# A change to a kernel

A Trainium2 kernel in raw Bass. Each change is traced through the code before it is run; then its result is given, and at the end why.

## The inputs

From the reference program:

~~~python
D_MODEL = 1024
BATCH = 1
SEQ = 256
DEPTH = 1
DEC_BATCH = 8
DEC_SEQ = 1
PAST_LEN = 2048
PAGE_SIZE = 128
EPS = 1e-6
GDN_HEADS = 8
GDN_DK = 128
GDN_DV = 128
CONV_W = 4
GDN_CHUNK = 64
MLA_HEADS = 8
Q_LORA = 512
KV_LORA = 512
NOPE_DIM = 128
ROPE_DIM = 64
V_DIM = 128
ROPE_THETA = 10000.0
Q_BLOCK = 128
MLA_SCALE = (NOPE_DIM + ROPE_DIM) ** -0.5
D_FF = 4 * D_MODEL
QKV_WIDTH = GDN_HEADS * (2 * GDN_DK + GDN_DV)
Z_WIDTH = GDN_HEADS * GDN_DV
LATENT_WIDTH = KV_LORA + ROPE_DIM
GATE_WIDTH = 2 * D_MODEL
OFF_Z = QKV_WIDTH
OFF_BETA = OFF_Z + Z_WIDTH
OFF_DECAY = OFF_BETA + GDN_HEADS
OFF_QDOWN = OFF_DECAY + GDN_HEADS
OFF_KVDOWN = OFF_QDOWN + Q_LORA
OFF_GATES = OFF_KVDOWN + LATENT_WIDTH
IN_WIDTH = OFF_GATES + GATE_WIDTH
IN_SPLITS = (OFF_Z, OFF_BETA, OFF_DECAY, OFF_QDOWN, OFF_KVDOWN, OFF_GATES)
kernel_name = 'hybrid_gdn_mla_gated_decoder_step'
~~~

The reference program's inputs, by name, type and shape:

~~~text
x_prompt: float32 [1, 256, 1024]
x_sample: float32 [8, 1, 1024]
cache_mla: float32 [1, 160, 128, 576]
state_gdn: float32 [1, 8, 8, 128, 128]
state_conv: float32 [1, 8, 3, 3072]
page_table: int32 [8, 16]
norm_mix: float32 [1, 1024]
w_in: float32 [1, 1024, 7248]
conv_w: float32 [1, 4, 3072]
a_log: float32 [1, 8]
dt_bias: float32 [1, 8]
gdn_norm: float32 [1, 128]
q_a_norm: float32 [1, 512]
w_uq: float32 [1, 512, 1536]
kv_a_norm: float32 [1, 512]
w_uk: float32 [1, 512, 1024]
w_uv: float32 [1, 512, 1024]
q_norm_nope: float32 [1, 128]
q_norm_rope: float32 [1, 64]
k_norm_nope: float32 [1, 128]
k_norm_rope: float32 [1, 64]
w_ya: float32 [1, 1024, 1024]
w_yb: float32 [1, 1024, 1024]
w_o: float32 [1, 1024, 1024]
norm_mlp: float32 [1, 1024]
w_up: float32 [1, 1024, 4096]
w_down: float32 [1, 4096, 1024]
~~~

## The kernel

This version passes the check below. Parts that the changes do not touch are left out, as marked.

~~~python
from contextlib import ExitStack
import numpy as np
import concourse.bass as bass
from concourse import mybir
F32 = mybir.dt.float32
F32R = mybir.dt.float32r
I32 = mybir.dt.int32
ALU = mybir.AluOpType
ACT = mybir.ActivationFunctionType
AX = mybir.AxisListType.X
RMAX = bass.bass_isa.ReduceOp.max
P = 128
D = 1024
TP = 256
NS = 8
T = TP + NS
KC = D // P
H = 8
EPS = 1e-6
SCALE = (128 + 64) ** -0.5
LAT = 512
ROPE = 64
LW = LAT + ROPE
PAST = 2048
PAGE = 128
PAGES = PAST // PAGE
NT = NS * PAGES
NG = NT // 4
OFF_BETA = 4096
OFF_QDOWN = OFF_BETA + 16
OFF_KV = OFF_QDOWN + 512
OFF_ROPE = OFF_KV + LAT
OFF_GATES = OFF_KV + LW
CONVW = 4
FF = 4 * D
CH = 128
LEVELS = 7
_at = 0
def _col(n):
    global _at
    a = _at
    _at += n
    return slice(a, _at)
C_ID, C_BD, C_ROT, C_ONE = _col(P), _col(P), _col(P), _col(P)
C_COS, C_SIN = _col(T), _col(T)
C_INCL, C_STRICT = _col(P), _col(P)
C_LVL = [_col(P) for _ in range(LEVELS)]
C_NEG = _col(3 * P)
C_ZW = _col(32)
C_ZP = _col(16)
C_RSC = _col(1)
C_RSG = _col(1)
C_ALL = _at
def constants():
# ... lines 55 to 63 left out
    c[:, C_COS] = np.tile(np.cos(ang).T, (4, 1))
    c[:, C_SIN] = np.tile(np.sin(ang).T, (4, 1))
# ... lines 66 to 79 left out
PR_CONV, PR_MIX, PR_QA, PR_KVA, PR_MLP, PR_GDN, PR_QN, PR_KN, PR_QR, PR_KR, PR_ALL = 0, 96, 104, 108, 112, 120, 121, 122, 123, 124, 125
SIDE = (["params", "x_sum", "kv_sum", "rope_raw", "decay_raw", "kr_sum", "qd_sum", "kr_rot", "nope_rows", "rope_rows"]
        + [f"nope{h}" for h in range(16)] + [f"rope{p}" for p in range(4)] + [f"rot{p}" for p in range(4)]
        + [f"row{k}" for k in range(6)])
SIDE_A = (["bg0", "bg1"] + [f"br{h}" for h in range(H)] + [f"gr{h}" for h in range(H)] + ["l2rows"] + [f"l2b{c}" for c in range(16)]
# ... lines 85 to 93 left out
SIDE_B = [f"rw{g}" for g in range(6)] + [f"cs{g}" for g in range(6)] + [f"vt{g}" for g in range(4)]
def a_count(name):
    return SIDE_A.index(name) + 1
def b_count(name):
    return SIDE_B.index(name) + 1
def side(name):
    return SIDE.index(name) + 1
FRONT_DONE = [("qeff_ready", 3), ("snew_ready", 1), ("yb_read", H), ("rows_out", 32)]
def build(nc, I, O):
    C_in, ctx = I["consts"], ExitStack()
    with ctx:
        sems = {}
        def S(name):
            if name not in sems:
                sems[name] = ctx.enter_context(nc.semaphore(name))
            return sems[name]
        taken = {}
        def place(name, shape, dt, off):
            off = (off + 31) // 32 * 32
            n = int(np.prod(shape[1:])) * 4
            taken[name] = (off, off + n)
            with ExitStack() as scope:
                if off:
                    scope.enter_context(nc.sbuf_tensor(f"below_{name}", [P, off // 4], F32))
                buffer = scope.enter_context(nc.sbuf_tensor(name, shape, dt))
            return buffer, off + n
# ... lines 120 to 127 left out
        qeff, o = place("qeff", [P, NS, 5, H], F32, o)
# ... lines 129 to 135 left out
        PERSIST = o
        ukh, o = place("ukh", [P, 4, D], F32R, o)
        ukl, o = place("ukl", [P, 4, D], F32R, o)
        ATT = o
# ... lines 140 to 146 left out
        QH = o
# ... lines 148 to 151 left out
        XN = o
# ... lines 153 to 199 left out
        LT = o
# ... lines 201 to 207 left out
        PROJ = o
# ... lines 209 to 227 left out
        x2n, _ = place("x2n", [P, KC, T], F32, taken["mT"][0])
        rel, o = place("rel", [P, 2, 4, T], F32, o)
        hsq, o = place("hsq", [P, 4, T], F32, o)
        ytok, o = place("ytok", [P, 3, D], F32, o)
        assert o <= 212800, o
        Hl, o = place("Hl", [P, 32, T], F32R, taken["yb"][0])
        assert o <= ATT
        o = ATT
        craw, o = place("craw", [P, 8, LW], F32, o)
        cTh, o = place("cTh", [P, 5, 512], F32R, o)
        cTl, o = place("cTl", [P, 5, 512], F32R, o)
        nath, o = place("nath", [P, 2, 4, 512], F32R, o)
        natl, o = place("natl", [P, 2, 4, 512], F32R, o)
        ksq, o = place("ksq", [P, 2, D], F32, o)
        qst, o = place("qst", [P, 5, P], F32R, o)
        pst, o = place("pst", [P, 2, 4, P], F32R, o)
        kss, o = place("kss", [P, 2, 4, H], F32, o)
        rk, o = place("rk", [P, 2, 4, H], F32, o)
        ssc, o = place("ssc", [P, 2, 4, H], F32, o)
        smax, o = place("smax", [P, 4, H], F32, o)
        pex, o = place("pex", [P, 2, 4, H], F32, o)
        mhalf, o = place("mhalf", [P, 4, H], F32, o)
        ssb, o = place("ssb", [48, 512], F32, o)
        sparts, o = place("sparts", [P, 4, 2, H], F32, o)
        pvs, o = place("pvs", [16, 512], F32, o)
        mall, o = place("mall", [P, NG, H], F32, o)
        lall, o = place("lall", [P, NG, H], F32, o)
        accT, o = place("accT", [P, NG, 4, H], F32, o)
        wall, o = place("wall", [P, NG, H], F32, o)
        mfin, o = place("mfin", [P, 3, NS, H], F32, o)
        lfin, o = place("lfin", [P, 2, NS, H], F32, o)
        gate, o = place("gate", [1, 1], F32, o)
# ... lines 260 to 264 left out
        ps = ctx.enter_context(nc.psum_tensor("ps", [P, 8, 512], F32))
# ... lines 266 to 281 left out
        NF = len(front)
        NP = NF
        NM = NP + 24
        QP = KC + 32
        QM = QP + 48
        wya, wyb, wo, wup, wdn = (I[n][0].rearrange("(c p) n -> p c n", p=P) for n in ("w_ya", "w_yb", "w_o", "w_up", "w_down"))
        UK = 4
        landed = []
        tot = [0] * 4
        for n, parts in enumerate(front):
            tot[n % 4] += 16 * len(parts)
            landed.append(tot[n % 4])
        landed_end = list(tot)
        def landed_later(ns, r):
            return landed_end[ns % 4] + 16 * ((ns - NF) // 4 + 1) + 16 * r
        def hi_of(n):
            return ukh[:, :, (n - UK) * 512:(n - UK + 1) * 512] if n in (UK, UK + 1) else wh[:, n % 2]
        def lo_of(n):
            return ukl[:, :, (n - UK) * 512:(n - UK + 1) * 512] if n in (UK, UK + 1) else wl[:, n % 2]
        trp = ps[:, 4:6, :].rearrange("p b n -> p (b n)")[:, 0:640].rearrange("p (c n) -> p c n", c=5)
        stp = ps[:, 6, 0:256].rearrange("p (t n) -> p t n", t=4)
        pvt = ps[:, 7, 0:64].rearrange("p (c n) -> p c n", c=4)
        def n_par(u):
            return u % 2
        def kps(u):
            return ps[:, 2 * (u % 2):2 * (u % 2) + 2, :]
        def b_bank(k):
            return ps[:, 4 + k % 4] if k < 12 else ps[:, k % 4]
        SPREAD = [SIDE_A[4 * k:min(4 * k + 4, SIDE_A.index("l2rows"))] for k in range(5)]
        def wait(eng, name, value):
            if not isinstance(value, int) or value > 0:
                eng.wait_ge(S(name), value)
        block = ctx.enter_context(nc.Block())
        @block.sync
        def _(sp):
# ... lines 317 to 338 left out
            def page(u, n):
                pg = sp.value_load(ptab[0:1, bass.ds(n, 1)] if not isinstance(n, int) else ptab[0:1, n:n + 1], min_val=0, max_val=I["cache_mla"].shape[1] - 1)
                sp.dma_start(craw[:, u, :], I["cache_mla"][0][bass.ds(pg, 1), :, :].rearrange("o p n -> p (o n)")).then_inc(S(f"page_landed{u}"), 16)
# ... lines 342 to 346 left out
            with sp.Fori(0, NT // 8 - 1) as i:
                for u in range(8):
# ... lines 349 to 351 left out
                    page(u, 8 * i + (u + 8))
            sp.wait_ge(S("k_done"), NT)
            sp.wait_ge(S("qk_done"), NG)
            sp.wait_ge(S("nat_hi"), NT)
            sp.wait_ge(S("nat_lo"), NT)
            sp.dma_start(scrow[:], I["state_conv"][0].rearrange("b w n -> (b w) n")).then_inc(S("scrow_landed"), 16)
            def load(ns, r, src):
                sp.wait_ge(S("w_hi"), ns - 3 + 4 * r)
                sp.wait_ge(S("w_lo"), ns - 3 + 4 * r)
                sp.dma_start(wraw[:, ns % 4], src).then_inc(S(f"w_landed{ns % 4}"), 16)
            def load_body(ns, r, w, col):
                for u in range(4):
                    load(ns + u, r, w[:, 4 * (u % 2):4 * (u % 2) + 4, bass.ds(col + 512 * (u // 2), 512)])
# ... lines 365 to 393 left out
        def _(g):
            nc.gpsimd.memset(wmisc[:], 0.0).then_inc(S("wmisc_clear"), 1)
            nc.gpsimd.memset(qeff[0:64, :, 4, :], 0.0).then_inc(S("qeff_clear"), 1)
            g.wait_ge(S("chunk_done"), 4 * NF)
            for c in range(4):
                i = nc.gpsimd.tensor_tensor(ukf[:, c, :], ukh[:, c, :].bitcast(F32), ukl[:, c, :].bitcast(F32), ALU.add)
            i.then_inc(S("ukf_ready"), 1)
            g.wait_ge(S("side_read"), len(SIDE))
            g.dma_start(O["rows_prompt"][0, 0].rearrange("(t p) n -> p t n", p=P), ltok[:, 0:2, :]).then_inc(S("rows_out"), 16)
            g.dma_start(O["rows_sample"][0, :, 0, :], ltok[0:NS, 2, :]).then_inc(S("rows_out"), 16)
            for w, val in FRONT_DONE:
                g.wait_ge(S(w), val)
            nc.gpsimd.memset(qst[:].bitcast(F32), 0.0).then_inc(S("att_clear"), 1)
            nc.gpsimd.memset(pst[:].bitcast(F32), 0.0).then_inc(S("att_clear"), 1)
            nc.gpsimd.memset(mhalf[:], -0.5).then_inc(S("att_clear"), 1)
            g.wait_ge(S("att_clear"), 3)
            def group(gg, y):
                g.wait_ge(S("ms_ready"), gg + 1)
                nc.gpsimd.tensor_tensor(rk[:, y], kss[:, y], mhalf[:], ALU.pow).then_inc(S("rk_ready"), 1)
                g.wait_ge(S("s_ready"), gg + 1)
                nc.gpsimd.tensor_tensor(gate[:], mhalf[0:1, 0, 0:1], mhalf[0:1, 0, 0:1], ALU.add)
                nc.gpsimd.partition_all_reduce(smax[:].rearrange("p t h -> p (t h)"), ssc[:, y].rearrange("p t h -> p (t h)"), P, RMAX).then_inc(S("smax_ready"), 1)
            with g.Fori(0, NG // 2) as i:
                for y in range(2):
                    group(2 * i + y, y)
            g.wait_ge(S("yb_ready"), 1)
            nc.gpsimd.memset(rw[:], 0.0).then_inc(S("rw_clear"), 1)
            def low_part(ns, r):
                g.wait_ge(S("w_hi"), ns + 1 + 4 * r)
                nc.gpsimd.tensor_tensor(wl[:, ns % 2], wraw[:, ns % 4], wh[:, ns % 2].bitcast(F32), ALU.subtract).then_inc(S("w_lo"), 1)
            g.wait_ge(S("w_lo"), NP + 12)
            for k in range(12):
# ... lines 426 to 429 left out
            nc.gpsimd.tensor_copy(T_[:], idb)
            nc.gpsimd.tensor_copy(U_[:], idb).then_inc(S("tu_ready"), 1)
            g.wait_ge(S("dt_exp"), 1)
            g.wait_ge(S("a_read"), a_count("br7"))
            nc.gpsimd.tensor_tensor(lT[:].rearrange("p (h n) i -> p h (n i)", n=2), dt_[:].rearrange("p (h n) i -> p h (n i)", n=2), br[:, :, 0:TP], ALU.mult).then_inc(S("lt_half"), 1)
            g.wait_ge(S("lt_half"), 1)
            nc.gpsimd.tensor_tensor(lT[:], lT[:], consts[:, C_STRICT].unsqueeze(1).to_broadcast([P, 16, CH]), ALU.mult).then_inc(S("lt_half"), 1)
            g.wait_ge(S("b_read"), b_count("vt3"))
            for u in range(16):
                i = nc.gpsimd.tensor_scalar(vt[:, u, :], vt[:, u, :], bg[:, u % 2, u // 2:u // 2 + 1], None, ALU.mult)
            i.then_inc(S("vb_ready"), 1)
            nc.gpsimd.tensor_copy(sm[:, 7].rearrange("p (s h) -> p s h", h=H), br[:, :, TP:T].rearrange("p h s -> p s h")).then_inc(S("beta_sample"), 1)
            g.wait_ge(S("a_read"), a_count("qk3"))
            g.wait_ge(S("eg_ready"), 1)
            nc.gpsimd.tensor_tensor(proj[:, 0:8, 0:TP], proj[:, 0:8, 0:TP], eg[:, :, 0:TP], ALU.mult).then_inc(S("qg_scaled"), 1)
            g.wait_ge(S("a_read"), a_count("urow"))
            for b in range(NS):
                if b >= 2:
                    g.wait_ge(S("a_done"), a_count(f"out{b - 2}_1"))
                nc.gpsimd.tensor_tensor(umask[b % 2][:], urow[:, 1, :].unsqueeze(1).to_broadcast([64, H, P]),
                                        consts[0:64, C_ID.start + 8 * b:C_ID.start + 8 * b + 8].unsqueeze(2).to_broadcast([64, H, P]), ALU.mult).then_inc(S("umask_ready"), 1)
            nc.gpsimd.tensor_copy(Bh[:], yb[:]).then_inc(S("yb_hi"), 1)
            g.wait_ge(S("yb_hi"), 1)
            nc.gpsimd.tensor_tensor(Bl[:], yb[:], Bh[:].bitcast(F32), ALU.subtract).then_inc(S("yb_split"), 1)
            for k in range(4):
                low_part(NM + k, 0)
        @block.scalar
        def _(act):
# ... lines 458 to 470 left out
            def hi(n):
                act.wait_ge(S(f"w_landed{n % 4}"), landed[n])
                before = {0: 0, 1: 0, UK: 1, UK + 1: 1, UK + 2: UK - 1, UK + 3: UK}.get(n, n - 1)
                if before:
                    act.wait_ge(S("chunk_done"), 4 * before)
                nc.scalar.activation(hi_of(n), wraw[:, n % 4], ACT.Copy).then_inc(S("w_hi"), 1)
            def square(out, src, sem):
                nc.scalar.activation(out, src, ACT.Square).then_inc(S(sem), 1)
            def sqrt(rows_, w):
                act.wait_ge(S("side_read"), w)
                nc.scalar.activation(rsq[0:rows_, 1], rsq[0:rows_, 0], ACT.Sqrt).then_inc(S("sqrt_done"), 1)
# ... lines 482 to 516 left out
            def turned_out(h):
                act.wait_ge(S("pt_done"), h + 1)
                if h >= 2:
                    act.wait_ge(S("pv_done"), h - 1)
                nc.scalar.activation(pT[:, h % 2, :], ps[:, 2, 0:384], ACT.Copy).then_inc(S("pt_read"), 1)
            for h in range(H):
                act.wait_ge(S("max_ready"), h + 1)
# ... lines 524 to 527 left out
                if h >= 2:
                    turned_out(h - 2)
            turned_out(H - 2)
            turned_out(H - 1)
            for w, val in FRONT_DONE:
                act.wait_ge(S(w), val)
            def split_hi(i, u):
                n = 8 * i + u
                act.wait_ge(S("tr_done"), n + 1)
                nc.scalar.activation(cTh[:, :, 128 * (u % 4):128 * (u % 4) + 128], trp, ACT.Copy).then_inc(S("ct_hi"), 1)
                act.wait_ge(S(f"page_landed{u}"), 16 * i + 16)
                if u % 4 == 0:
                    wait(act, "pv_used", 2 * i + u // 4 - 1)
                nc.scalar.activation(nath[:, u // 4, u % 4, :], craw[:, u, 0:LAT], ACT.Copy).then_inc(S("nat_hi"), 1)
            def body_act(i, first, last):
                for u in range(8):
                    n, y, t = 8 * i + u, u // 4, u % 4
                    prev = not (first and y == 0)
                    if u < 7:
                        split_hi(i, u + 1)
                    elif not last:
                        split_hi(i + 1, 0)
                    if t == 1 and prev:
                        act.wait_ge(S("sub_ready"), 2 * i + y)
                        nc.scalar.activation(pex[:, 1 - y], ssc[:, 1 - y], ACT.Exp).then_inc(S("pex_ready"), 1)
                    if t == 3:
                        act.wait_ge(S("qk_done"), 2 * i + y + 1)
                        nc.scalar.activation(ssb[:], ps[0:48, 6, :], ACT.Copy).then_inc(S("ssb_ready"), 1)
                    act.wait_ge(S("k_done"), n + 1)
                    wait(act, "kss_done", n - 1)
                    nc.scalar.activation(ksq[:, n_par(u)], kps(u), ACT.Square).then_inc(S("ksq_ready"), 1)
                    if t == 2 and prev:
                        act.wait_ge(S("pv_used"), 2 * i + y)
                        wait(act, "pvt_done", 2 * i + y - 1)
                        nc.scalar.activation(pvs[:], ps[0:16, 7, :], ACT.Copy).then_inc(S("pvs_ready"), 1)
            split_hi(0, 0)
            body_act(0, True, False)
# ... lines 565 to 569 left out
            act.wait_ge(S("pv_used"), NG)
            nc.scalar.activation(pvs[:], ps[0:16, 7, :], ACT.Copy).then_inc(S("pvs_ready"), 1)
            act.wait_ge(S("mfin_ready"), 1)
            nc.scalar.activation(wall[:], wall[:], ACT.Exp).then_inc(S("wall_ready"), 1)
            nc.scalar.activation(mfin[:, 2], mfin[:, 1], ACT.Exp).then_inc(S("wall_ready"), 1)
            def hi_at(ns, r):
                act.wait_ge(S(f"w_landed{ns % 4}"), landed_later(ns, r))
                act.wait_ge(S("chunk_done"), 4 * (ns - 1) + 16 * r)
                nc.scalar.activation(wh[:, ns % 2], wraw[:, ns % 4], ACT.Copy).then_inc(S("w_hi"), 1)
            def copy_b(name, dst, src):
                k = SIDE_B.index(name)
                act.wait_ge(S("b_done"), k + 1)
                nc.scalar.activation(dst, src(b_bank(k)), ACT.Copy).then_inc(S("b_read"), 1)
            act.wait_ge(S("pv_used"), NG)
            hi_at(NP, 0)
# ... lines 585 to 598 left out
            def silu(c):
                act.wait_ge(S("conv_done"), c + 1)
                nc.scalar.activation(proj[:, c, 0:TP], ysc[:, c % 4, 0:TP], ACT.Silu).then_inc(S("silu_done"), 1)
# ... lines 602 to 653 left out
            def body_hi(r):
                for u in range(4):
                    hi_at(NM + (u + 2) % 4, r + (u + 2) // 4)
# ... lines 657 to 663 left out
            def relu_group(g, i):
                for j in range(4):
                    act.wait_ge(S("chunk_done"), 4 * (NM + 12 + 2 * g + 1) + j + 1 + 16 * i)
                    if j == 0:
                        act.wait_ge(S("h_split"), 2 * i + g + 1)
                    nc.scalar.activation(rel[:, g, j, :], ps[:, j, 0:T], ACT.Relu).then_inc(S("acc_read"), 1)
# ... lines 670 to 677 left out
        def _(v):
            V = nc.vector
            links = [0]
            def link(ins):
                links[0] += 1
                ins.then_inc(S("dve_link"), 1)
                v.wait_ge(S("dve_link"), links[0])
            def lo(n):
                v.wait_ge(S("w_hi"), n + 1)
                V.tensor_tensor(lo_of(n), wraw[:, n % 4], hi_of(n).bitcast(F32), ALU.subtract).then_inc(S("w_lo"), 1)
            def acc(n, j, q, dst, norm=None):
                v.wait_ge(S("chunk_done"), 4 * n + j + 1)
                if norm is None:
                    V.tensor_copy(dst, ps[:, q % 4, 0:dst.shape[-1]]).then_inc(S("acc_read"), 1)
                else:
                    V.tensor_tensor(dst, ps[:, q % 4, 0:dst.shape[-1]], norm, ALU.mult).then_inc(S("acc_read"), 1)
# ... lines 694 to 708 left out
            def split(src, h_, l_, sem, count=1):
                link(V.tensor_copy(h_, src))
                V.tensor_tensor(l_, src, h_.bitcast(F32), ALU.subtract).then_inc(S(sem), count)
            for c in range(KC):
                v.wait_ge(S("xT_done"), c + 1)
# ... lines 714 to 806 left out
            def probs(h):
                v.wait_ge(S("exp_done"), h + 1)
                link(V.reciprocal(ls[:, h, :], ls[:, h, :]))
                V.tensor_scalar(pr[:, h % 3, 0:128], pr[:, h % 3, 0:128], ls[:, h, 0:1], None, ALU.mult)
                V.tensor_scalar(pr[:, h % 3, 128:384], pr[:, h % 3, 128:384], ls[:, h, 1:2], None, ALU.mult).then_inc(S("p_ready"), 1)
            def out_head(h):
                v.wait_ge(S("pv_done"), h + 1)
                V.tensor_copy(yb[:, h, 0:TP], ps[:, 3, 0:TP]).then_inc(S("yb_read"), 1)
# ... lines 815 to 841 left out
            v.wait_ge(S("qe_done"), H)
            V.tensor_copy(qeff[:, :, 0:4, :], ps[:, 6, 0:256].rearrange("p (c h s) -> p s c h", c=4, h=H)).then_inc(S("qeff_ready"), 1)
            qx = qeff[:, :, 4, :].rearrange("p s (a b) -> p a b s", b=2)
            V.tensor_copy(qx[64:128, :, 1, :], qr[64:128, :, TP:T]).then_inc(S("qeff_ready"), 1)
            v.wait_ge(S("qr64_landed"), 16)
            V.tensor_copy(qx[64:128, :, 0, :], qr64[64:128]).then_inc(S("qeff_ready"), 1)
            v.wait_ge(S("qk_sum"), 1)
            V.tensor_copy(snew[:], ps[:, 7, 0:64]).then_inc(S("snew_ready"), 1)
            v.wait_ge(S("att_clear"), 3)
            def split_lo(i, u):
                n = 8 * i + u
                v.wait_ge(S("ct_hi"), n + 1)
                tok = slice(128 * (u % 4), 128 * (u % 4) + 128)
                V.tensor_tensor(cTl[:, :, tok], trp, cTh[:, :, tok].bitcast(F32), ALU.subtract).then_inc(S("ct_lo"), 1)
                v.wait_ge(S("nat_hi"), n + 1)
                V.tensor_tensor(natl[:, u // 4, u % 4, :], craw[:, u, 0:LAT], nath[:, u // 4, u % 4, :].bitcast(F32), ALU.subtract).then_inc(S("nat_lo"), 1)
            def queries(i, s):
                wait(v, "qk_done", 2 * i)
                V.tensor_copy(qst[:, 0:4, 0:8], qeff[:, s, 0:4, :].rearrange("p o c h -> p (o c) h"))
                V.tensor_copy(qst[:, 4, 32:40], qeff[:, s, 4, :].rearrange("p o h -> p (o h)")).then_inc(S("qst_hi"), 1)
                v.wait_ge(S("qst_hi"), i + 1)
                V.tensor_tensor(qst[:, 0:4, 8:16], qeff[:, s, 0:4, :].rearrange("p o c h -> p (o c) h"), qst[:, 0:4, 0:8].bitcast(F32), ALU.subtract)
                V.tensor_tensor(qst[:, 4, 40:48], qeff[:, s, 4, :].rearrange("p o h -> p (o h)"), qst[:, 4, 32:40].bitcast(F32), ALU.subtract).then_inc(S("qst_ready"), 1)
            def probabilities(gg, y):
                v.wait_ge(S("pex_ready"), gg + 1)
                V.tensor_copy(pst[:, y, :, 0:8], pex[:, y]).then_inc(S("pst_hi"), 1)
                V.tensor_reduce(lall[:, bass.ds(gg, 1), :].rearrange("p o h -> p (o h)"), pex[:, y].rearrange("p t h -> p h t"), AX, ALU.add)
                v.wait_ge(S("pst_hi"), gg + 1)
                V.tensor_tensor(pst[:, y, :, 8:16], pex[:, y], pst[:, y, :, 0:8].bitcast(F32), ALU.subtract).then_inc(S("pst_ready"), 1)
            def maxima(gg, y):
                v.wait_ge(S("smax_ready"), gg + 1)
                m = mall[:, bass.ds(gg, 1), :].rearrange("p o h -> p (o h)")
                V.tensor_reduce(m, smax[:].rearrange("p t h -> p h t"), AX, ALU.max).then_inc(S("mall_ready"), 1)
                v.wait_ge(S("mall_ready"), gg + 1)
                V.tensor_tensor(ssc[:, y], ssc[:, y], mall[:, bass.ds(gg, 1), :].to_broadcast([P, 4, H]), ALU.subtract).then_inc(S("sub_ready"), 1)
            def scaled(gg, y):
                v.wait_ge(S("st_done"), gg + 1)
                parts = ps[:, 6, 0:256].rearrange("p (t n) -> p t n", n=32)[:, :, 0:16]
                V.tensor_reduce(sparts[:].rearrange("p t a h -> p (t a) h"), parts.rearrange("p t (a h) -> p t h a", a=2), AX, ALU.add).then_inc(S("s_parts"), 1)
                v.wait_ge(S("s_parts"), gg + 1)
                v.wait_ge(S("rk_ready"), gg + 1)
                V.tensor_tensor(ssc[:, y], sparts[:, :, 0, :], rk[:, y], ALU.mult).then_inc(S("s_half"), 1)
                v.wait_ge(S("s_half"), gg + 1)
                V.tensor_tensor(ssc[:, y], sparts[:, :, 1, :], ssc[:, y], ALU.add).then_inc(S("s_ready"), 1)
            def body_dve(i, s, first, last):
                queries(i, s)
                for u in range(8):
                    n, y, t = 8 * i + u, u // 4, u % 4
# ... lines 890 to 897 left out
                    v.wait_ge(S("ksq_ready"), n + 1)
                    V.tensor_reduce(kss[:, y, t, :], ksq[:, n_par(u)].rearrange("p (h d) -> p h d", h=H), AX, ALU.add).then_inc(S("kss_done"), 1)
                    if t == 0 and prev:
                        scaled(gp, 1 - y)
# ... lines 902 to 908 left out
            def latent_sum(gg):
                v.wait_ge(S("pvt_done"), gg + 1)
                V.tensor_reduce(accT[:, bass.ds(gg, 1), :, :].rearrange("p o c h -> p (o c) h"), pvt.rearrange("p c (a h) -> p c h a", a=2), AX, ALU.add).then_inc(S("accT_ready"), 1)
            split_lo(0, 0)
            body_dve(0, bass.ds(0, 1), True, False)
# ... lines 914 to 925 left out
            V.tensor_tensor(wall[:].rearrange("p (s g) h -> p s g h", g=4), mall[:].rearrange("p (s g) h -> p s g h", g=4),
                            mfin[:, 0].unsqueeze(2).to_broadcast([P, NS, 4, H]), ALU.subtract)
            V.tensor_tensor(mfin[:, 1], sn, mfin[:, 0], ALU.subtract).then_inc(S("mfin_ready"), 1)
            v.wait_ge(S("wall_ready"), 2)
            link(V.tensor_tensor(lall[:], lall[:], wall[:], ALU.mult))
            V.tensor_reduce(lfin[:, 0], lall[:].rearrange("p (s g) h -> p s h g", g=4), AX, ALU.add).then_inc(S("lpart_ready"), 1)
            link(V.tensor_tensor(accT[:], accT[:], wall[:].unsqueeze(2).to_broadcast([P, NG, 4, H]), ALU.mult))
            V.tensor_reduce(olat[:].rearrange("p s c h -> p s (c h)"), accT[:].rearrange("p (s g) c h -> p s (c h) g", g=4), AX, ALU.add)
# ... lines 934 to 940 left out
            def lo_at(ns, r):
                v.wait_ge(S("w_hi"), ns + 1 + 4 * r)
                V.tensor_tensor(wl[:, ns % 2], wraw[:, ns % 4], wh[:, ns % 2].bitcast(F32), ALU.subtract).then_inc(S("w_lo"), 1)
            lo_at(NP, 0)
            lo_at(NP + 1, 0)
            v.wait_ge(S("yb_sample"), 1)
            V.tensor_copy(yb[:, :, TP:T], ps[:, 7, 0:64].rearrange("p (h s) -> p h s", h=H)).then_inc(S("yb_ready"), 1)
            def a_bank(name):
                k = SIDE_A.index(name)
                v.wait_ge(S("a_done"), k + 1)
                return ps[:, 4 + k % 4]
            def group_out(g, i):
                for j in range(4):
                    v.wait_ge(S("chunk_done"), 4 * (NP + 2 * g + 1) + j + 1 + 16 * i)
                    V.tensor_tensor(proj[:, bass.ds(8 * i + 4 * g + j, 1), :].rearrange("p o n -> p (o n)"), ps[:, j, 0:T], rx[:], ALU.mult).then_inc(S("acc_read"), 1)
# ... lines 956 to 980 left out
            def conv(c):
                if c >= 4:
                    v.wait_ge(S("silu_done"), c - 3)
                y, x = ysc[:, c % 4], proj[:, c]
                w_ = [par[:, PR_CONV + 24 * k + c:PR_CONV + 24 * k + c + 1] for k in range(CONVW)]
                link(V.tensor_scalar(y[:, 0:TP], x[:, 0:TP], w_[3], None, ALU.mult))
                for back in range(1, CONVW):
                    ins = V.scalar_tensor_tensor(y[:, back:TP], x[:, 0:TP - back], w_[3 - back], y[:, back:TP], ALU.mult, ALU.add)
                    if back < CONVW - 1:
                        link(ins)
                ins.then_inc(S("conv_done"), 1)
            def tap(k):
                return par[:, PR_CONV + 24 * k:PR_CONV + 24 * k + 24].unsqueeze(2).to_broadcast([P, 24, NS])
            def sample_conv():
                v.wait_ge(S("b_read"), b_count("cs5"))
                xs = proj[:, 0:24, TP:T]
                link(V.tensor_tensor(xs, xs, tap(3), ALU.mult))
                for k in range(CONVW - 1):
                    link(V.tensor_tensor(sconv[:], csT[:].rearrange("p c (s w) -> p c s w", w=3)[:, :, :, k], tap(k), ALU.mult))
                    ins = V.tensor_tensor(xs, xs, sconv[:], ALU.add)
                    if k < 2:
                        link(ins)
                ins.then_inc(S("sconv_done"), 1)
            def spread_out(name):
                b_, n = a_bank(name), int(name[2:])
                if name.startswith("bg"):
                    V.tensor_copy(bg[:, n, :], b_[:, 0:64]).then_inc(S("a_read"), 1)
                else:
                    V.tensor_copy((br if name.startswith("br") else gr)[:, n, :], b_[:, 0:T]).then_inc(S("a_read"), 1)
# ... lines 1010 to 1023 left out
            V.tensor_copy(cols[:, 0], bg[:, :, 32:40]).then_inc(S("gr_ready"), 1)
            V.tensor_tensor(cols[:, 1], gr[:, :, 0:TP].rearrange("p h (n i) -> p n h i", n=2)[:, :, :, CH - 1], bg[:, :, 32:40], ALU.subtract).then_inc(S("kdiff_ready"), 1)
            for h in range(H):
                for n in range(2):
# ... lines 1028 to 1031 left out
            def newton(rows_, dst, k, scale, sem):
                v.wait_ge(S("sqrt_done"), k)
                r = rsq[0:rows_]
                link(V.reciprocal(r[:, 1], r[:, 1]))
                link(V.tensor_tensor(r[:, 2], r[:, 1], r[:, 1], ALU.mult))
                link(V.tensor_tensor(r[:, 2], r[:, 2], r[:, 0], ALU.mult))
                link(V.tensor_scalar(r[:, 2], r[:, 2], -0.5, 1.5, ALU.mult, ALU.add))
                V.scalar_tensor_tensor(dst, r[:, 1], scale, r[:, 2], ALU.mult, ALU.mult).then_inc(S(sem), 1)
# ... lines 1040 to 1062 left out
            def small(k):
                return sm[:, k].rearrange("p (s h) -> p s h", h=H)
            v.wait_ge(S("tu_ready"), 1)
            for s_ in range(LEVELS):
# ... lines 1067 to 1071 left out
                for g in range(4):
                    us = slice(4 * g, 4 * g + 4)
                    if s_ < LEVELS - 1:
                        b_ = a_bank(f"t{s_}_{g}")
                        V.tensor_tensor(T_[:, us, :], T_[:, us, :], b_.rearrange("p (u n) -> p u n", u=4), ALU.subtract).then_inc(S("a_read"), 1)
                    b_ = a_bank(f"u{s_}_{g}")
                    V.tensor_tensor(U_[:, us, :], U_[:, us, :], b_.rearrange("p (u n) -> p u n", u=4), ALU.subtract).then_inc(S("a_read"), 1)
            v.wait_ge(S("a_read"), a_count(f"u{LEVELS - 1}_3"))
            for g in range(2):
# ... lines 1081 to 1108 left out
            def sample_of(c0):
                return proj[:, c0:c0 + 8, TP:T].rearrange("p h s -> p s h")
# ... lines 1111 to 1149 left out
            def merged(r, g, out):
                for j in range(4):
                    v.wait_ge(S("chunk_done"), 4 * (NM + 4 * r + 2 * g + 1) + j + 1)
                    out(4 * g + j, ps[:, j, 0:T])
            def gated_b(c, b_):
                V.tensor_tensor(mT[:, c, :], b_, proj[:, 40 + c, :], ALU.mult).then_inc(S("acc_read"), 1)
            def gated_a(c, b_):
                V.tensor_tensor(mtmp[:, c % 4, :], b_, proj[:, 32 + c, :], ALU.mult).then_inc(S("acc_read"), 1)
                v.wait_ge(S("acc_read"), QM + 8 + c + 1)
                V.tensor_tensor(mT[:, c, :], mT[:, c, :], mtmp[:, c % 4, :], ALU.add).then_inc(S("m_part"), 1)
            def residual(c, b_):
                V.tensor_tensor(xT[:, c, :], xT[:, c, :], b_, ALU.add).then_inc(S("acc_read"), 1)
            def split_m(g):
                v.wait_ge(S("m_part"), 4 * g + 4)
                cs = slice(4 * g, 4 * g + 4)
                split(mT[:, cs, :], Bh[:, cs, :], Bl[:, cs, :], "m_ready")
            def split_x2(g):
                v.wait_ge(S("acc_read"), QM + 16 + 4 * g + 4)
                cs = slice(4 * g, 4 * g + 4)
                link(V.tensor_tensor(x2n[:, cs, :], xT[:, cs, :], par[:, PR_MLP + 4 * g:PR_MLP + 4 * g + 4].unsqueeze(2).to_broadcast([P, 4, T]), ALU.mult))
                split(x2n[:, cs, :], Ah[:, cs, :], Al[:, cs, :], "h_split")
# ... lines 1171 to 1227 left out
        def _(pe):
# ... lines 1229 to 1231 left out
            def begin(name):
                k = side(name) - 1
                if k >= 4:
                    pe.wait_ge(S("side_read"), k - 3)
                return ps[:, 4 + k % 4]
            def bank(q):
                if q >= 4:
                    pe.wait_ge(S("acc_read"), q - 3)
                return ps[:, q % 4]
# ... lines 1241 to 1255 left out
            for c in range(KC):
                b = bank(c)
                for t in range(2):
                    nc.tensor.transpose(b[:, 128 * t:128 * t + 128], xtok[:, t, 128 * c:128 * c + 128], ident)
                nc.tensor.transpose(b[:, TP:T], xtok[0:NS, 2, 128 * c:128 * c + 128], ident[0:NS, 0:NS]).then_inc(S("xT_done"), 1)
            pe.wait_ge(S("params_landed"), 16 * 12)
            nc.tensor.transpose(begin("params")[:, 0:PR_ALL], prow[0:PR_ALL, :], ident[0:PR_ALL, 0:PR_ALL]).then_inc(S("side_done"), 1)
            def sum_of(name, c0, n, last=True):
                b = begin(name)
                for c in range(n):
                    i = mm(b[:, 0:T], ones, sq[:, c0 + c, :], start=c == 0, stop=c == n - 1)
                i.then_inc(S("side_done"), 1)
            def window(r, n):
                return consts[:, C_ZW.start + 15 - r:C_ZW.start + 15 - r + n]
            def head_sums(b, r0):
                for h in range(H):
                    i = mm(b[0:16, 0:T], window(r0 + h, 16), sq[:, h, :], start=r0 == 8 and h == 0, stop=r0 == 0 and h == H - 1)
                return i
# ... lines 1274 to 1340 left out
            def scores(h):
                if h >= 2:
                    pe.wait_ge(S("sc_read"), h - 1)
                b = ps[:, h % 2]
                r = slice(64 * (h % 2), 64 * (h % 2) + 64)
                mm(b[:, 0:128], qn[:, h, 0:128], kn[:, h, 0:128], start=True, stop=False)
                mm(b[:, 0:128], qr[r, h // 2, 0:128], krT[r, 0:128], start=False, stop=True)
                mm(b[:, 128:384], qn[:, h, 128:256], kn[:, h, 0:256], start=True, stop=False)
                mm(b[:, 128:384], qr[r, h // 2, 128:256], krT[r, 0:256], start=False, stop=True).then_inc(S("sc_done"), 1)
            def transposed(h):
                pe.wait_ge(S("p_ready"), h + 1)
                if h >= 1:
                    pe.wait_ge(S("pt_read"), h)
                for j in range(3):
                    i = nc.tensor.transpose(ps[:, 2, 128 * j:128 * j + 128], pr[:, h % 3, 128 * j:128 * j + 128], ident)
                i.then_inc(S("pt_done"), 1)
            def weighed(h):
                pe.wait_ge(S("pt_read"), h + 1)
                if h >= 1:
                    pe.wait_ge(S("yb_read"), h)
                b, hd = ps[:, 3], slice(128 * h, 128 * h + 128)
                mm(b[:, 0:128], vtok[:, 0, hd], pT[:, h % 2, 0:128], start=True, stop=True)
                mm(b[:, 128:256], vtok[:, 0, hd], pT[:, h % 2, 128:256], start=True, stop=False)
                mm(b[:, 128:256], vtok[:, 1, hd], pT[:, h % 2, 256:384], start=False, stop=True).then_inc(S("pv_done"), 1)
# ... lines 1365 to 1389 left out
            def turned(h):
                if h >= 2:
                    pe.wait_ge(S("ukT_read"), h - 1)
                for c in range(4):
                    i = nc.tensor.transpose(ps[:, 4 + h % 2, 128 * c:128 * c + 128], ukf[:, c, 128 * h:128 * h + 128], ident)
                i.then_inc(S("ukT_done"), 1)
# ... lines 1396 to 1402 left out
                i.then_inc(S("qe_done"), 1)
            pe.wait_ge(S("qk_ready"), 1)
            mm(ps[:, 7, 0:64], ones, qk[:, 0], start=True, stop=False)
            mm(ps[:, 7, 0:64], ones, qk[:, 1], start=False, stop=True).then_inc(S("qk_sum"), 1)
            for w, val in FRONT_DONE:
                pe.wait_ge(S(w), val)
            def transposes(i, u):
                n = 8 * i + u
                pe.wait_ge(S(f"page_landed{u}"), 16 * i + 16)
                wait(pe, "ct_lo", n)
                for c in range(4):
                    nc.tensor.transpose(ps[:, 4, 128 * c:128 * c + 128], craw[:, u, 128 * c:128 * c + 128], ident)
                nc.tensor.transpose(ps[:, 5, 0:128], craw[:, u, LW - 128:LW], ident).then_inc(S("tr_done"), 1)
            def keys(i, u, columns_of=None):
                n = 8 * i + u
                tok = slice(128 * (u % 4), 128 * (u % 4) + 128)
                pe.wait_ge(S("ct_lo"), n + 1)
                wait(pe, "ksq_ready", n - 1)
                for half_ in range(2):
                    out, cols = kps(u)[:, half_], slice(512 * half_, 512 * half_ + 512)
                    for c in range(4):
                        if columns_of is not None and half_ == 1 and c == 2:
                            pe.wait_ge(S("ssb_ready"), columns_of + 1)
                        if columns_of is not None and half_ == 1 and c == 3:
                            wait(pe, "pvs_ready", columns_of)
                        mm(out, cTh[:, c, tok], ukh[:, c, cols], start=c == 0, stop=False)
                        mm(out, cTh[:, c, tok], ukl[:, c, cols], start=False, stop=False)
                        k = mm(out, cTl[:, c, tok], ukh[:, c, cols], start=False, stop=c == 3)
                k.then_inc(S("k_done"), 1)
            def query_products(gg, i):
                pe.wait_ge(S("qst_ready"), i + 1)
                wait(pe, "s_ready", gg)
                for c in range(5):
                    mm(ps[:, 6, :], qst[:, c, :], cTh[:, c, :], start=c == 0, stop=False)
                    k = mm(ps[:, 6, :], qst[:, c, :], cTl[:, c, :], start=False, stop=c == 4)
                k.then_inc(S("qk_done"), 1)
            def score_columns(gg):
                for t in range(4):
                    k = nc.tensor.transpose(stp[:, t, 0:48], ssb[:, 128 * t:128 * t + 128], ident[0:48, 0:48])
                k.then_inc(S("st_done"), 1)
            def weigh(gg, y):
                pe.wait_ge(S("pst_ready"), gg + 1)
                wait(pe, "accT_ready", gg)
                for t in range(4):
                    mm(ps[:, 7, :], pst[:, y, t, :], nath[:, y, t, :], start=t == 0, stop=False)
                    k = mm(ps[:, 7, :], pst[:, y, t, :], natl[:, y, t, :], start=False, stop=t == 3)
                k.then_inc(S("pv_used"), 1)
            def latent_columns():
                for c in range(4):
                    k = nc.tensor.transpose(pvt[:, c, :], pvs[:, 128 * c:128 * c + 128], ident[0:16, 0:16])
                k.then_inc(S("pvt_done"), 1)
            def body_pe(i, first, last):
                for u in range(8):
                    n, y, t = 8 * i + u, u // 4, u % 4
                    prev = not (first and y == 0)
                    if t == 3:
                        pe.wait_ge(S("ct_lo"), n + 1)
                        query_products(2 * i + y, i)
                    if u < 7:
# ... lines 1462 to 1487 left out
            def unit_at(ns, r, mh, ml, first, last, drained=None, bank0=0):
                pe.wait_ge(S("w_lo"), ns + 1 + 4 * r)
                for j in range(4):
                    if first and drained is not None:
                        pe.wait_ge(S("acc_read"), drained + j)
                    out = ps[:, bank0 + j, 0:T]
                    for kc in range(4):
                        w_hi, w_lo = wh[:, ns % 2, kc, 128 * j:128 * j + 128], wl[:, ns % 2, kc, 128 * j:128 * j + 128]
                        mm(out, w_hi, mh[:, kc, :], start=first and kc == 0, stop=False)
                        mm(out, w_hi, ml[:, kc, :], start=False, stop=False)
                        k = mm(out, w_lo, mh[:, kc, :], start=False, stop=last and kc == 3)
                    k.then_inc(S("chunk_done"), 1)
            def body(ns, r, q0, mh, ml, beside=None):
                for u in range(4):
                    ks = slice(4 * (u % 2), 4 * (u % 2) + 4)
                    unit_at(ns + u, r, mh[:, ks], ml[:, ks], u % 2 == 0, u % 2 == 1, q0 + 2 * u - 3)
                    if beside:
                        beside(u)
# ... lines 1506 to 1508 left out
            def begin_a(name):
                k = SIDE_A.index(name)
                if k >= 4:
                    pe.wait_ge(S("a_read"), k - 3)
                else:
                    pe.wait_ge(S("b_read"), b_count("cs5"))
                return ps[:, 4 + k % 4]
            def begin_b(name):
                k = SIDE_B.index(name)
                if k >= 4:
                    pe.wait_ge(S("b_read"), k - 3)
                return b_bank(k)
            def a_done(k):
                k.then_inc(S("a_done"), 1)
            def b_done(k):
                k.then_inc(S("b_done"), 1)
            def rows_of_state(g):
                b = begin_b(f"rw{g}")
                for c in range(4):
                    k = nc.tensor.transpose(b[0:11, 128 * c:128 * c + 128], proj[:, 4 * g + c, TP - 3:T], ident)
                b_done(k)
            def columns_of_state(g):
                b = begin_b(f"cs{g}")
                for c in range(4):
                    k = nc.tensor.transpose(b[:, 24 * c:24 * c + 24], scrow[:, 128 * (4 * g + c):128 * (4 * g + c) + 128], ident[0:24, 0:24])
                b_done(k)
            def spread(name):
                n = int(name[2:])
                if name.startswith("bg"):
                    a_done(nc.tensor.transpose(begin_a(name)[:, 0:64], rw[:, CH * n:CH * n + CH], ident[0:64, 0:64]))
                else:
                    col = C_ID.start + n + (32 if name.startswith("gr") else 0)
                    a_done(mm(begin_a(name)[:, 0:T], consts[0:64, col:col + 1].to_broadcast([64, P]), rw[:], start=True, stop=True))
# ... lines 1542 to 1578 left out
            def four(name, g, product):
                b = begin_a(name)
                for w in range(4):
                    k = product(b[:, CH * w:CH * w + CH], 4 * g + w)
                a_done(k)
            def chunk(c0, u):
                return proj[:, c0 + u // 2, CH * (u % 2):CH * (u % 2) + CH]
# ... lines 1586 to 1620 left out
            def second_output(out, h):
                mm(out, st[:, h, :], chunk(0, 2 * h + 1), start=True, stop=False)
                return mm(out, uu[:, h, :], aqT[:, 2 * h + 1, :], start=False, stop=True)
# ... lines 1624 to 1663 left out
            def first_up(u):
                if u == 0:
                    pe.wait_ge(S("xsq_ready"), 1)
                    b = begin_a("x2_sum")
                    for c in range(KC):
                        k = mm(b[:, 0:T], ones, xsq[:, c, :], start=c == 0, stop=c == KC - 1)
                    a_done(k)
                    pe.wait_ge(S("h_split"), 2)
# ... lines 1672 to 1688 left out
INPUTS = ["x_prompt", "x_sample", "cache_mla", "state_gdn", "state_conv", "page_table", "norm_mix", "w_in", "conv_w", "a_log",
          "dt_bias", "gdn_norm", "q_a_norm", "w_uq", "kv_a_norm", "w_uk", "w_uv", "q_norm_nope", "q_norm_rope", "k_norm_nope",
          "k_norm_rope", "w_ya", "w_yb", "w_o", "norm_mlp", "w_up", "w_down"]
OUTPUTS = [("y_prompt", (1, TP, D)), ("y_sample", (NS, 1, D)), ("rows_prompt", (1, 1, TP, LW)), ("gdn_prompt", (1, 1, H, P, P)),
           ("conv_prompt", (1, 1, CONVW - 1, 3 * D)), ("rows_sample", (1, NS, 1, LW)), ("gdn_sample", (1, NS, H, P, P)),
           ("conv_sample", (1, NS, CONVW - 1, 3 * D))]
def kernel(**inputs):
    import concourse.bacc as bacc
    from concourse.bass_utils import run_bass_kernel_spmd
    nc = bacc.Bacc("TRN2", target_bir_lowering=False, num_devices=1)
    arrays = {n: np.ascontiguousarray(inputs[n]) for n in INPUTS}
    arrays["consts"] = constants()
    I = {n: nc.dram_tensor(n, a.shape, mybir.dt.from_np(a.dtype), kind="ExternalInput").ap() for n, a in arrays.items()}
    O = {n: nc.dram_tensor(n, shape, F32, kind="ExternalOutput").ap() for n, shape in OUTPUTS}
    build(nc, I, O)
    r = run_bass_kernel_spmd(nc, [arrays], core_ids=[0])
    return tuple(r.results[0][n] for n, _ in OUTPUTS)
~~~

## The check

Each version is built for the chip and then run in the instruction-level simulator with its race detector on. The run must end, and the outputs must be finite and agree with the reference within bounds. A version can fail by a data race, a semaphore race, a deadlock, NaN or inf, wrong values, a read of memory that it has not written, or a refusal by the build. The simulator fills memory that was never written with NaN and refuses most reads of bytes that still belong to an earlier tile.

## Change 1, to the kernel above

~~~diff
--- before.py
+++ after.py
@@ -234,12 +234,13 @@
         assert o <= ATT
         o = ATT
         craw, o = place("craw", [P, 8, LW], F32, o)
-        cTh, o = place("cTh", [P, 5, 512], F32R, o)
-        cTl, o = place("cTl", [P, 5, 512], F32R, o)
+        cTh, o = place("cTh", [P, 4, 512], F32R, o)
+        cTl, o = place("cTl", [P, 4, 512], F32R, o)
+        cTr, o = place("cTr", [P, 5, 512], F32, o)
         nath, o = place("nath", [P, 2, 4, 512], F32R, o)
         natl, o = place("natl", [P, 2, 4, 512], F32R, o)
         ksq, o = place("ksq", [P, 2, D], F32, o)
-        qst, o = place("qst", [P, 5, P], F32R, o)
+        qst, o = place("qst", [P, 5, 32], F32, o)
         pst, o = place("pst", [P, 2, 4, P], F32R, o)
         kss, o = place("kss", [P, 2, 4, H], F32, o)
         rk, o = place("rk", [P, 2, 4, H], F32, o)
@@ -247,7 +248,7 @@
         smax, o = place("smax", [P, 4, H], F32, o)
         pex, o = place("pex", [P, 2, 4, H], F32, o)
         mhalf, o = place("mhalf", [P, 4, H], F32, o)
-        ssb, o = place("ssb", [48, 512], F32, o)
+        ssb, o = place("ssb", [P, 512], F32, o)
         sparts, o = place("sparts", [P, 4, 2, H], F32, o)
         pvs, o = place("pvs", [16, 512], F32, o)
         mall, o = place("mall", [P, NG, H], F32, o)
@@ -299,7 +300,7 @@
         def lo_of(n):
             return ukl[:, :, (n - UK) * 512:(n - UK + 1) * 512] if n in (UK, UK + 1) else wl[:, n % 2]
         trp = ps[:, 4:6, :].rearrange("p b n -> p (b n)")[:, 0:640].rearrange("p (c n) -> p c n", c=5)
-        stp = ps[:, 6, 0:256].rearrange("p (t n) -> p t n", t=4)
+        stp = ps[:, 6, :].rearrange("p (t n) -> p t n", t=4)
         pvt = ps[:, 7, 0:64].rearrange("p (c n) -> p c n", c=4)
         def n_par(u):
             return u % 2
@@ -403,7 +404,7 @@
             g.dma_start(O["rows_sample"][0, :, 0, :], ltok[0:NS, 2, :]).then_inc(S("rows_out"), 16)
             for w, val in FRONT_DONE:
                 g.wait_ge(S(w), val)
-            nc.gpsimd.memset(qst[:].bitcast(F32), 0.0).then_inc(S("att_clear"), 1)
+            nc.gpsimd.memset(qst[:], 0.0).then_inc(S("att_clear"), 1)
             nc.gpsimd.memset(pst[:].bitcast(F32), 0.0).then_inc(S("att_clear"), 1)
             nc.gpsimd.memset(mhalf[:], -0.5).then_inc(S("att_clear"), 1)
             g.wait_ge(S("att_clear"), 3)
@@ -534,7 +535,11 @@
             def split_hi(i, u):
                 n = 8 * i + u
                 act.wait_ge(S("tr_done"), n + 1)
-                nc.scalar.activation(cTh[:, :, 128 * (u % 4):128 * (u % 4) + 128], trp, ACT.Copy).then_inc(S("ct_hi"), 1)
+                tok = slice(128 * (u % 4), 128 * (u % 4) + 128)
+                nc.scalar.activation(cTh[:, :, tok], trp[:, 0:4], ACT.Copy).then_inc(S("ct_hi"), 1)
+                if u % 4 == 0:
+                    wait(act, "qk_done", 2 * i + u // 4)
+                nc.scalar.activation(cTr[:, :, tok], trp, ACT.Copy).then_inc(S("ct_raw"), 1)
                 act.wait_ge(S(f"page_landed{u}"), 16 * i + 16)
                 if u % 4 == 0:
                     wait(act, "pv_used", 2 * i + u // 4 - 1)
@@ -552,7 +557,7 @@
                         nc.scalar.activation(pex[:, 1 - y], ssc[:, 1 - y], ACT.Exp).then_inc(S("pex_ready"), 1)
                     if t == 3:
                         act.wait_ge(S("qk_done"), 2 * i + y + 1)
-                        nc.scalar.activation(ssb[:], ps[0:48, 6, :], ACT.Copy).then_inc(S("ssb_ready"), 1)
+                        nc.scalar.activation(ssb[:], ps[:, 6, :], ACT.Copy).then_inc(S("ssb_ready"), 1)
                     act.wait_ge(S("k_done"), n + 1)
                     wait(act, "kss_done", n - 1)
                     nc.scalar.activation(ksq[:, n_par(u)], kps(u), ACT.Square).then_inc(S("ksq_ready"), 1)
@@ -852,16 +857,13 @@
                 n = 8 * i + u
                 v.wait_ge(S("ct_hi"), n + 1)
                 tok = slice(128 * (u % 4), 128 * (u % 4) + 128)
-                V.tensor_tensor(cTl[:, :, tok], trp, cTh[:, :, tok].bitcast(F32), ALU.subtract).then_inc(S("ct_lo"), 1)
+                V.tensor_tensor(cTl[:, :, tok], trp[:, 0:4], cTh[:, :, tok].bitcast(F32), ALU.subtract).then_inc(S("ct_lo"), 1)
                 v.wait_ge(S("nat_hi"), n + 1)
                 V.tensor_tensor(natl[:, u // 4, u % 4, :], craw[:, u, 0:LAT], nath[:, u // 4, u % 4, :].bitcast(F32), ALU.subtract).then_inc(S("nat_lo"), 1)
             def queries(i, s):
                 wait(v, "qk_done", 2 * i)
                 V.tensor_copy(qst[:, 0:4, 0:8], qeff[:, s, 0:4, :].rearrange("p o c h -> p (o c) h"))
-                V.tensor_copy(qst[:, 4, 32:40], qeff[:, s, 4, :].rearrange("p o h -> p (o h)")).then_inc(S("qst_hi"), 1)
-                v.wait_ge(S("qst_hi"), i + 1)
-                V.tensor_tensor(qst[:, 0:4, 8:16], qeff[:, s, 0:4, :].rearrange("p o c h -> p (o c) h"), qst[:, 0:4, 0:8].bitcast(F32), ALU.subtract)
-                V.tensor_tensor(qst[:, 4, 40:48], qeff[:, s, 4, :].rearrange("p o h -> p (o h)"), qst[:, 4, 32:40].bitcast(F32), ALU.subtract).then_inc(S("qst_ready"), 1)
+                V.tensor_copy(qst[:, 4, 8:16], qeff[:, s, 4, :].rearrange("p o h -> p (o h)")).then_inc(S("qst_ready"), 1)
             def probabilities(gg, y):
                 v.wait_ge(S("pex_ready"), gg + 1)
                 V.tensor_copy(pst[:, y, :, 0:8], pex[:, y]).then_inc(S("pst_hi"), 1)
@@ -876,8 +878,7 @@
                 V.tensor_tensor(ssc[:, y], ssc[:, y], mall[:, bass.ds(gg, 1), :].to_broadcast([P, 4, H]), ALU.subtract).then_inc(S("sub_ready"), 1)
             def scaled(gg, y):
                 v.wait_ge(S("st_done"), gg + 1)
-                parts = ps[:, 6, 0:256].rearrange("p (t n) -> p t n", n=32)[:, :, 0:16]
-                V.tensor_reduce(sparts[:].rearrange("p t a h -> p (t a) h"), parts.rearrange("p t (a h) -> p t h a", a=2), AX, ALU.add).then_inc(S("s_parts"), 1)
+                V.tensor_reduce(sparts[:].rearrange("p t a h -> p t (a h)"), stp.rearrange("p t (c n) -> p t n c", c=4)[:, :, 0:16, :], AX, ALU.add).then_inc(S("s_parts"), 1)
                 v.wait_ge(S("s_parts"), gg + 1)
                 v.wait_ge(S("rk_ready"), gg + 1)
                 V.tensor_tensor(ssc[:, y], sparts[:, :, 0, :], rk[:, y], ALU.mult).then_inc(S("s_half"), 1)
@@ -1410,6 +1411,7 @@
                 n = 8 * i + u
                 pe.wait_ge(S(f"page_landed{u}"), 16 * i + 16)
                 wait(pe, "ct_lo", n)
+                wait(pe, "ct_raw", n)
                 for c in range(4):
                     nc.tensor.transpose(ps[:, 4, 128 * c:128 * c + 128], craw[:, u, 128 * c:128 * c + 128], ident)
                 nc.tensor.transpose(ps[:, 5, 0:128], craw[:, u, LW - 128:LW], ident).then_inc(S("tr_done"), 1)
@@ -1432,13 +1434,15 @@
             def query_products(gg, i):
                 pe.wait_ge(S("qst_ready"), i + 1)
                 wait(pe, "s_ready", gg)
-                for c in range(5):
-                    mm(ps[:, 6, :], qst[:, c, :], cTh[:, c, :], start=c == 0, stop=False)
-                    k = mm(ps[:, 6, :], qst[:, c, :], cTl[:, c, :], start=False, stop=c == 4)
+                pe.wait_ge(S("ct_raw"), 4 * gg + 4)
+                for c in range(4):
+                    mm(ps[32 * c:32 * c + 32, 6, :], qst[:, c, :], cTr[:, c, :], start=True, stop=False)
+                for t in range(4):
+                    k = mm(ps[32 * t:32 * t + 32, 6, 128 * t:128 * t + 128], qst[:, 4, :], cTr[:, 4, 128 * t:128 * t + 128], start=False, stop=True)
                 k.then_inc(S("qk_done"), 1)
             def score_columns(gg):
                 for t in range(4):
-                    k = nc.tensor.transpose(stp[:, t, 0:48], ssb[:, 128 * t:128 * t + 128], ident[0:48, 0:48])
+                    k = nc.tensor.transpose(stp[:, t, :], ssb[:, 128 * t:128 * t + 128], ident)
                 k.then_inc(S("st_done"), 1)
             def weigh(gg, y):
                 pe.wait_ge(S("pst_ready"), gg + 1)
~~~

### Trace

1. The hunks in order.
   - Buffers: `cTh`, `cTl` shrink from 5 to 4 chunks; new `cTr` [P,5,512] F32; `qst` becomes [P,5,32] F32; `ssb` grows from 48 to 128 partitions.
   - `stp` covers all 512 columns of bank 6.
   - The `qst` memset loses its bitcast.
   - `split_hi`: `cTh` takes `trp[:, 0:4]`; a second copy fills `cTr` and increments `ct_raw`, behind a `qk_done` wait at u%4==0.
   - `body_act`: `ssb` reads all 128 partitions of bank 6.
   - `split_lo` subtracts 4 chunks; `queries` loses the low parts and `qst_hi`; rope columns move to 8:16.
   - `scaled` reduces over four quadrants.
   - `transposes` waits for `ct_raw`; `query_products` becomes eight matmuls at partitions 32c; `score_columns` transposes 128×128.

2. Space. `cTh` and `cTl` go from 10240 to 8192 bytes each, `cTr` adds 10240, `qst` goes from 2560 to 640. The net is 6144 − 1920 = +4224 bytes per partition. The attention buffers from `craw` to `gate` add up to 100640 before and 104864 after. `ATT` depends on omitted allocations, so the total cannot be formed. The printed cap for another phase is 212800. `ssb` used 2048 bytes per partition before and still does.

3. Does the shift put a live buffer under a later load? The sync engine waits `k_done`, `qk_done`, `nat_hi` and `nat_lo` before `scrow`, and not `pv_used`, so `nath` must not lie under those loads. `nath` moves up, from 38912 to 45056 bytes past `ATT`; everything before it (`craw`, `cTh`, `cTl`, `cTr`) is covered by those four waits, since the last reader of `cTr` increments `qk_done`. The zone that is free early has grown. Addresses of `scrow` and `wraw` are left out, and so are those that the upper small buffers might meet after moving 4224 bytes.

4. Is `cTr` filled before its read? At i=0, `split_hi(0,0..3)` makes `ct_raw` 4, and `query_products(0,0)` waits `ct_raw >= 4`. Group 1 waits for 8; at i=7, group 15 waits for 64; the last group 31 waits for 128. Each count equals exactly the copies of the groups up to that one, and all come from ScalarE.

5. Is `cTr` overwritten too early? At n=4, ScalarE waits `qk_done >= 1` before columns 0:128. At n=8 it waits for 2. Later copies at u=5..7 follow in the ScalarE queue. The increment sits on the last matmul, and matmuls complete in order, so the earlier seven are finished too.

6. Can that wait form a cycle? In `body_act` at u=3, `split_hi(i,4)` comes before the `ssb` copy. It needs `qk_done` 1. Group 0 needs `ct_raw` 4, done by `split_hi(0,3)` at u=2; `qst_ready` 1; and `wait(pe, "s_ready", 0)`, which is nothing. None needs the blocked copy. At u=7, `split_hi(1,0)` needs `qk_done` 2, and group 1 needs `s_ready` 1. That comes from `scaled(0)` at DVE u=4, after `ssb` was copied at u=3. DVE reaches it after `ksq_ready` 5, which ScalarE gives at u=4. No cycle appears in the printed lines; parts of `body_pe` and `body_dve` are left out.

7. Bank 4 and 5 reuse. `transposes` at n waits both `ct_lo` n and `ct_raw` n, so tile 1's transposes wait for both readers of tile 0. The write after read is closed for both engines.

8. Two readers of bank 4. ScalarE increments `ct_hi` on the first copy and then starts `cTr` from `trp`. DVE waits only `ct_hi >= n + 1` and reads `trp[:, 0:4]`, which is bank 4. Nothing orders these two reads; for u=1,2,3 they overlap almost surely. Before the change ScalarE was done when DVE began. The Trainium skill's PSUM page says ScalarE-read with VectorE-read on one bank and quadrant raises a collision on the chip. No bytes are written by either, so as a data race on memory there is no conflict. Whether the simulator's detector treats two reads as a bank conflict no printed line decides; this stays open as a real risk.

9. Matmul legality. `qst[:, c, :]` is [128,32], `cTr[:, c, :]` is [128,512], the output is `ps[32c:32c+32, 6, :]`: 32 partitions, one bank. The tensor engine page of the Trainium skill allows output starts at 0/32/64/96 as column tiles and 512 columns of any dtype. Both operands are F32, so none is a mixed F32R pair. The body of `mm` is left out; `scores` already sends it operands at a shifted start partition.

10. Accumulation. The c-th matmul has `start=True` and clears only bank 6, quadrant c. The rope matmul into quadrant t, columns 128t to 128t+127, has `start=False` and finds the bits set by the first matmul in that quadrant, so it adds. The other quadrants keep their bits. No clear comes between, because all four starts are issued first.

11. Values. Partition 32c+h, h<8, holds chunk c's latent product. Rows 32c+8..15 are zero from the cleared `qst` columns, except quadrant t in token columns 128t, where the rope product lands once. Could the rope query pollute rows 0:8? `qst[:, 4, 0:8]` is never written after the memset, so it adds zero. Rows 16..31 are zeros and finite. All 128 rows of bank 6 are written before ScalarE reads them.

12. Transposes and reduction. `stp[:, t, 32c+n]` is token tile t, quadrant c, row n. The view "p t n c" with n 0:16 is [P,4,16,4], reduced over c; the output `sparts` as "p t (a h)" is [P,4,16]. a=0 is the latent sum and a=1 the rope score, just what the two following instructions take. Three free dimensions, as before. One PSUM input on DVE is allowed.

13. Bank 6 and `ssb` reuse. `score_columns` overwrites the whole bank after `keys` waits `ssb_ready`; the next `query_products` waits `s_ready` gg, after `scaled` read it. `ssb` is rewritten after `qk_done` gg+1, behind `score_columns(gg-1)` in TensorE order, as far as the omitted calls keep their places.

14. Removed wait. `qst_hi` ordered the low-part reads of `qst`; those reads are gone. The remaining copies write disjoint columns, the second carries `qst_ready`, and DVE is a FIFO. `queries` still waits `qk_done` 2i before overwriting. The memset happens before `att_clear` 3, for which DVE waits. `keys` uses only chunks 0..3 of `cTh` and `cTl`, so the lost fifth chunk has no printed reader.

15. Weighing. Counts, arithmetic, initialisation and reuse close. The riskiest new access is the `cTr` read of bank 4 beside the DVE read; its memory order against the next writer closes with `wait(pe, "ct_raw", n)`, while the read pair itself is unordered. If the check counts that pair, the first failure would be a bank conflict. The unseen space total and overlays are smaller risks. The forecast leans to a pass, since neither access of the pair writes.

Verdict before the run: it passes the check (chance of passing: 66 in 100).

### Result

The version failed with a data race.

~~~text
PsumBankConflict: PSUM bank conflict (core 0): DVE READ(ps) and the earlier Activation READ(ps) both use PSUM bank 4, partitions 0-31, and nothing orders them: the earlier instruction is Activation instruction #64 and engine DVE is only synchronized with Activation instructions through #63.
Prior Instruction I-924 : ACT Activation out=[dt.float32@cTr_set:[[2560, 128], [512, 5], [1, 128]]] in=[dt.float32@ps_set+2048:[[4096, 128], [1, 640]], 0, 1, 0] func=ActivationFunctionType.Copy  update:S[ct_raw]++1
Current Instruction I-2079 : DVE TensorTensor wait:S[ct_hi]>=1 out=[dt.float32r@cTl_set:[[2048, 128], [512, 4], [1, 128]]] in=[dt.float32@ps_set+2048:[[4096, 128], [1, 512]], dt.float32@cTh_set:[[2048, 128], [512, 4], [1, 128]]] op=AluOpType.subtract  update:S[ct_lo]++1
~~~

## Trying a fix

Step 8 found it. Activation #64 (I-924) is the `cTr` copy, updating `ct_raw`; DVE's I-2079 waits only `ct_hi`>=1, so it is synchronized through #63, in bank 4. `split_lo` must also wait for `ct_raw` at n + 1, keeping both copies.

~~~diff
--- before.py
+++ after.py
@@ -857,4 +857,5 @@
                 n = 8 * i + u
                 v.wait_ge(S("ct_hi"), n + 1)
+                v.wait_ge(S("ct_raw"), n + 1)
                 tok = slice(128 * (u % 4), 128 * (u % 4) + 128)
                 V.tensor_tensor(cTl[:, :, tok], trp[:, 0:4], cTh[:, :, tok].bitcast(F32), ALU.subtract).then_inc(S("ct_lo"), 1)
~~~

Each tile adds one to `ct_raw`, so n + 1 puts the subtraction behind both copies. The copy's `qk_done` wait adds no visible cycle: `query_products` precedes the next group's transposes, likely also at u = 7 in the left-out lines. The later banks' counts look ordered. The larger risks are the 4224-byte shift against buffers left out and the quadrant accumulation, which the first fault may have hidden. Chance of passing: 72 in 100.

The patched version passed the check.

The pass confirms that ordering both ScalarE copies before the subtraction clears the conflict and closes no cycle; the forecast's likely placing at u = 7 rested on left-out lines, and the patched version was not run on a chip. The line cures the fault and keeps the whole change. It gives up the overlap of the subtraction with the `cTr` copy, and at u%4==0 the subtraction now also stands behind the `qk_done` wait.

## Why change 1 failed

Two engines on one PSUM bank and the same partitions have to be ordered even when both only read: the failing run's message applies this rule, and the Trainium skill's PSUM page measured such ScalarE and VectorE reads colliding, mostly with wrong data, so a chip would be harmed where they overlap. Before the change a single ScalarE read of `trp` carried `ct_hi`, so it had finished when VectorE began.

The trace in hindsight. Step 8 found the exact pair and left it open as a real risk. It reasoned that "No bytes are written by either, so as a data race on memory there is no conflict", but the check reports such a pair as a bank conflict, under data race. Its remark that "no printed line decides" how the detector treats two reads was fair, since the text of the check does not say. Yet the PSUM page that it cites counts reads against reads on the chip, and the pair was plainly unordered, so a failure was the better forecast.

Step 15 repeated the error, leaning to a pass "since neither access of the pair writes". Step 7 is right but answers only the write-after-read with the next transposes; `wait(pe, "ct_raw", n)` cannot order VectorE against ScalarE. The net of +4224 bytes in step 2, the offsets in step 3 and the `ct_raw` counts in step 4 recount correctly. The totals in step 2 do not quite: `place` adds 4 bytes for `gate`, which gives 100612 and 104836, and the trace's 100640 and 104864 come out only if `gate` is rounded up to 32 bytes.

Step 6's finding of no cycle also holds in the patched version, where VectorE waits for `ct_raw` too and the run still ended.

To carry over. When a change adds a second PSUM read on one engine, check that another engine's access to the same bank and quadrant is ordered with each of those reads, for instance by a wait on a semaphore that the last of them carries; on trn2 two unordered reads by ScalarE and VectorE can already collide.
